# A change to a kernel

A Trainium2 kernel in raw Bass. Each change is traced through the code before it is run; then its result is given, and at the end why.

## The inputs

From the reference program:

~~~python
D_MODEL = 1024
BATCH = 1
SEQ = 512
DEPTH = 1
RET_HEADS = 4
RET_QK_DIM = 128
RET_V_DIM = 256
MLSTM_HEADS = 4
MLSTM_QK_DIM = 128
MLSTM_V_DIM = 256
CONV_WIDTH = 4
CHUNK = 128
ROPE_BASE = 10000.0
N_GROUPS = 4
EXPERTS_PER_GROUP = 8
N_EXPERTS = N_GROUPS * EXPERTS_PER_GROUP
TOP_K = 2
D_EXPERT = 512
MOE_BLOCK = 128
NORM_EPS = 1e-6
RET_QK = RET_HEADS * RET_QK_DIM
RET_V = RET_HEADS * RET_V_DIM
M_QK = MLSTM_HEADS * MLSTM_QK_DIM
M_V = MLSTM_HEADS * MLSTM_V_DIM
IN_SPLITS = (RET_QK, RET_QK, RET_V, RET_V, M_QK, M_QK, M_V, M_V, MLSTM_HEADS, MLSTM_HEADS, D_MODEL, D_MODEL)
D_IN = RET_QK * 2 + RET_V * 2 + M_QK * 2 + M_V * 2 + MLSTM_HEADS * 2 + D_MODEL * 2
kernel_name = "hybrid_retention_mlstm_hmoe"
_drawn_inputs = setup_inputs
def setup_inputs(seed: int = 0) -> dict:
    key = jax.random.key(seed)
    ks = jax.random.split(key, 24)
    L, D = DEPTH, D_MODEL
    def nrm(k, shape, scale):
        return jax.random.normal(k, shape, jnp.float32) * scale
    return {
        "x": nrm(ks[0], (BATCH, SEQ, D), 1.0),
        "norm_mix_w": 1.0 + nrm(ks[1], (L, D), 0.02),
        "w_in": nrm(ks[2], (L, D, D_IN), D ** -0.5),
        "ret_gn_w": 1.0 + nrm(ks[3], (L, RET_V), 0.02),
        "w_ret_branch": nrm(ks[4], (L, RET_V, D), RET_V ** -0.5),
        "mlstm_conv_w": nrm(ks[5], (L, CONV_WIDTH, 1, 2 * M_QK), CONV_WIDTH ** -0.5),
        "mlstm_conv_b": nrm(ks[6], (L, 2 * M_QK), 0.01),
        "b_igate": nrm(ks[7], (L, MLSTM_HEADS), 0.1),
        "b_fgate": jnp.linspace(3.0, 6.0, MLSTM_HEADS, dtype=jnp.float32)[None, :] + nrm(ks[8], (L, MLSTM_HEADS), 0.1),
        "mlstm_gn_w": 1.0 + nrm(ks[9], (L, M_V), 0.02),
        "w_mlstm_branch": nrm(ks[10], (L, M_V, D), M_V ** -0.5),
        "w_out": nrm(ks[11], (L, D, D), D ** -0.5),
        "norm_ffn_w": 1.0 + nrm(ks[12], (L, D), 0.02),
        "w_group": nrm(ks[13], (L, D, N_GROUPS), D ** -0.5),
        "b_group": nrm(ks[14], (L, N_GROUPS), 0.01),
        "w_expert_router": nrm(ks[15], (L, D, N_EXPERTS), D ** -0.5),
        "b_expert_router": nrm(ks[16], (L, N_EXPERTS), 0.01),
        "w_gate": nrm(ks[17], (L, N_EXPERTS, D, D_EXPERT), D ** -0.5),
        "w_up": nrm(ks[18], (L, N_EXPERTS, D, D_EXPERT), D ** -0.5),
        "w_down": nrm(ks[19], (L, N_EXPERTS, D_EXPERT, D), D_EXPERT ** -0.5),
        "norm_final_w": 1.0 + nrm(ks[20], (D,), 0.02),
    }
def setup_inputs(seed=0):
    import zlib
    import numpy as np
    out = dict(_drawn_inputs(seed))
    spreads = {}
    factors = {'ret_gn_w': 16.858,
     'mlstm_conv_b': 4.263,
     'b_igate': 64.0,
     'mlstm_gn_w': 10.724,
     'b_group': 16.979,
     'b_expert_router': 14.912,
     'norm_final_w': 8.726,
     'norm_ffn_w': 5.019}
    for name, (base, spread) in spreads.items():
        noise = np.random.default_rng([zlib.crc32(name.encode()), seed]).standard_normal(out[name].shape)
        drawn = base * np.exp(spread * noise) if base else spread * noise
        out[name] = jnp.asarray(drawn.astype(out[name].dtype))
    for name, factor in factors.items():
        out[name] = (out[name] * factor).astype(out[name].dtype)
    return out
~~~

## The kernel

This version passes the check below. Parts that the changes do not touch are left out, as marked.

~~~python
import concourse.bass as bass
from concourse import mybir
from contextlib import ExitStack
F32 = mybir.dt.float32
F32R = mybir.dt.float32r
F16 = mybir.dt.float16
I32 = mybir.dt.int32
ALU = mybir.AluOpType
ACT = mybir.ActivationFunctionType
AX = mybir.AxisListType
P = 128
T = 512
D = 1024
TT = T // P
# ... lines 15 to 19 left out
NE, NG, EG = 32, 4, 8
FE = 512
KF = FE // P
CAP = 64
# ... lines 24 to 31 left out
B_RQ, B_RK, B_MQ, B_MK, B_RV, B_MV, B_RG, B_GR, B_GM, B_MO, B_WR, B_WM, B_WO = 0, 1, 2, 3, 4, 6, 8, 10, 12, 14, 16, 18, 20
# ... lines 33 to 49 left out
ML_FIRST = ATTENTION[0]
DECAYS = (9, 10, 11, 12)
DECAY_EXPS = (10, 11, 12, 13)
QUERIES = (12, 13, 15, 20)
HALF = P // 2
LEAD = RING - 1
WAKE = 22
MIX_RAW = 3
MOE_RAW = 22
PAIRS = NE // 2
# ... lines 60 to 65 stand in the diff
K_IDENT = 16
K_RMASK = K_IDENT + P
K_NOTYET = K_RMASK + H * P
K_BEFORE = K_NOTYET + P
K_QDEC = K_BEFORE + P
K_COS = K_QDEC + H * P
K_SIN = K_COS + TT * 64
K_SLOT = K_SIN + TT * 64
K_PRIO = K_SLOT + CAP
K_SELH = K_PRIO + NE
# ... lines 76 to 79 left out
def hybrid_block(nc, x, norm_mix_w, w_in, ret_gn_w, w_ret, conv_w, conv_b, b_i, b_f, mlstm_gn_w, w_mlstm, w_out,
                 norm_ffn_w, w_group, b_group, w_router, b_router, w_gate, w_up, w_down, norm_final_w, consts, out):
    ctx = ExitStack()
    with ctx:
# ... lines 84 to 86 left out
        def sem(name):
            return ctx.enter_context(nc.semaphore(name))
# ... lines 89 to 105 left out
        convx = [at(f"convx{s}", k, [P, 4, 3 + T]) for s, k in enumerate((80, 128))]
# ... lines 107 to 110 left out
        rsg = [at(f"rsg{s}", k, [P, 512]) for s, k in enumerate((194 + K_QDEC * 4 / KB, 194 + K_COS * 4 / KB, 194 + K_RMASK * 4 / KB, 44.0625))]
# ... lines 112 to 122 left out
        raw_moe = [at(f"raw_moe{s}", k, [P, 4, 512]) for s, k in
                   enumerate([64, 72, 0, 8, 16, 24, 80, 88, 144.0625, 152.0625, 104, 120, TOP, TOP + 8, 32, 40, 48, 56, 96, 112, 194.5625, 186.0625])]
# ... lines 125 to 129 left out
        raw_mix = [at(f"raw_mix{s}", k, [P, 4, 512]) for s, k in enumerate((144.0625, 152.0625, 160.0625, 56))]
# ... lines 131 to 151 left out
        wrhot = at("wrhot", 184.0625, [P, 2, 2, TT * NE])
# ... lines 153 to 155 left out
        brt = at("brt", 189.3125, [P, 36])
        rt = at("rt", 189.5625, [P, 8, TT * NE])
# ... lines 158 to 176 left out
        stat = small("stat", [P, 4, 16])
# ... lines 178 to 182 left out
        over = Small.top - 2 * P * 4 / KB
        wk = small("wk", [P, 2, P])
        what = at("what", over, [P, 2, TT, NE], F16)
        lg = at("lg", over + 1, [P, TT, 36])
# ... lines 187 to 195 left out
        onesq = small("onesq", [P, P])
        ones16 = at("ones16", Small.top, [P, P], F16)
        before16 = at("before16", Small.top + 0.25, [P, P], F16)
        hot16 = at("hot16", Small.top + 0.5, [P, TT * NE], F16)
        prio = at("prio", Small.top + 0.75, [P, NE])
        rsq = small("rsq", [P, DV])
        assert Small.top <= TOP and base + (TOP + 16) * KB <= nc.sbuf_usable_end, (Small.top, base, nc.sbuf_usable_end)
        pj = ctx.enter_context(nc.psum_tensor("pj", [P, 4, 512], F32))
        cb = ctx.enter_context(nc.psum_tensor("cb", [P, 4, 512], F32))
        x_dram = nc.dram_tensor("x_scratch", [T, D], F32).ap()
# ... lines 206 to 212 stand in the diff
        pair_used = sem("pairs_used")
        full = [sem(f"bank_full{i}") for i in range(4)]
        free = [sem(f"bank_free{i}") for i in range(4)]
        v_own, a_own, p_own = sem("vector_own"), sem("scalar_own"), sem("pool_own")
        sq_ok, var_ok, root_ok = sem("squares"), sem("variance"), sem("root")
        vT, vC, zero_ok = sem("vectors_turned"), sem("vector_columns"), sem("memsets")
        xs_ok = sem("x_scaled")
        at_ok = sem("slots_ready")
        it_ok, wrt_ok = sem("slot_numbers_ready"), sem("router_weights_ready")
        hT_ps, hTh_ok, hTl_ok = sem("h_turned"), sem("h_heads"), sem("h_tails")
        gwh_ok, gwl_ok, g_ps, grow_a = sem("gate_w_then_h_sum_heads"), sem("gate_w_then_h_sum_tails"), sem("gates_in_psum"), sem("gate_rows_copied")
        f_abs, f_log, grow_ok, gtiny, gcol_ok = (sem(n) for n in (
            "forget_abs", "forget_log", "gate_rows_ready", "gate_columns_in_psum", "gate_columns_ready"))
        gex_in, gex_ok = sem("gate_exponents"), sem("gate_exps")
        gd_out, gb_in, gmix_ok, dt_in, dt_ok, wint_ok = (sem(n) for n in (
            "G_in_dram_then_third_weight_sums_in", "G_broadcast_in", "G_by_head", "decay_exponents", "decay_ready", "inter_weight_ready"))
        rope_ok, rqT_ps, rqT_ok, rkT_ps, rkT_ok = (sem(n) for n in (
            "rotated_then_h_sums", "rq_turned", "rqT_ready", "rk_turned", "rkT_ready"))
        r_s, r_st, r_o, r_out, r_R = (sem(n) for n in ("ret_scores", "ret_masked", "ret_products", "ret_out", "ret_state"))
        conv_a, conv_v, conv_s, mqk_ok, wq_ok = (sem(n) for n in (
            "conv_first_tap", "conv_taps", "conv_sigmoid", "mqk_ready", "weighted_q_ready"))
        m_s, m_st, m_wk, m_o, m_rc, m_C, m_h = (sem(n) for n in (
            "ml_scores", "ml_weighted", "ml_keys", "ml_products", "ml_denominator", "ml_state", "ml_out"))
        gs_ok, ret_ok, mo_v, hm_ok = sem("gate_sigmoids"), sem("ret_gated"), sem("ml_gated"), sem("ml_normed")
        sum_ok = sem("weight_sums_ready")
# ... lines 238 to 244 stand in the diff
        gat, ww_ok, wt_ps, wt_ok, tok_c, now_ok = (sem(n) for n in (
            "gathered", "weights_by_expert", "weights_in_psum", "weight_table_ready", "token_column", "pair_columns"))
        xT_ps, xT_ok, first_used = sem("pair_x_turned"), sem("pair_x_copied"), sem("first_chunks_used")
        g_f, u_f, y_f = sem("gate_full"), sem("up_full"), [sem("y_full_left"), sem("y_full_right")]
        sg_ok, h_ok, ht_ps, hf_ok = (sem(n) for n in ("gate_silu", "inner_ready", "inner_turned", "inner_copied"))
        yh_ok, yl_ok, oh_ok, c_ps, c_add = (sem(n) for n in ("y_heads", "y_tails", "token_hot", "combined", "combined_added"))
        fc_ps, fadd, fin_ok, out_in = (sem(n) for n in ("last_combined", "last_added", "out_ready", "out_stored"))
        past = sem("past_waits")
        block = ctx.enter_context(nc.Block())
        def chunk_of(m):
            n, k = divmod(m, PAIR_CHUNKS)
            return n, k // 4, k % 4 // 2, k % 2
# ... lines 257 to 260 left out
        def place(m):
            return m if m < GUEST else m - 1
        def chunk_at(q):
            return q if q < GUEST else q + 1
        def weights_of(m):
            return guest if m == GUEST else raw_moe[place(m) % MOE_RAW]
        def wait_chunk_used(eng, r, m):
            n, kind, half, a = chunk_of(m)
            if half == 0:
                eng.wait_ge(first_used, r * (6 * PAIRS) + 6 * n + 2 * kind + 2)
            else:
                eng.wait_ge((g_f, u_f, y_f[1])[kind], r * (2 * PAIRS) + 2 * n + 2)
# ... lines 273 to 345 left out
            return rsg[tile][:, :] if FAST[p] == B_RG else msg[:, tile, :]
        def bank_view(p, k):
            return pj[:, k, :].rearrange("p (c n) -> p c n", c=2) if FAST[p] in (B_GR, B_GM, B_MV) else pj[:, k, :]
        def ret_step(n):
            return n % 8 // 2, 2 * (n // 8) + n % 2
        def states_by(n):
            return 6 * (n // 8) + min(n % 8 + 1, 6)
        def mix_k(m):
            return m if m < KD else KD + (m - 4) % KD
        def wait_chunk(eng, r, m):
# ... lines 356 to 361 stand in the diff
        @block.sync
        def _(sp):
            def x_tile(t):
                sp.dma_start(xt[:, t, :], x[0][t * P:(t + 1) * P, :]).then_inc(x_in[t], 16)
            def mix_chunk(n):
                b, half = divmod(n, 2)
                if b < B_WR:
                    w, c0 = w_in[0], IN_COLS[b]
                else:
                    w, c0 = (w_ret, w_mlstm, w_out)[(b - B_WR) // 2][0], 512 * (b % 2)
# ... lines 372 to 375 left out
                elif m >= MIX_RAW:
                    sp.wait_ge(wl_ok, entry(B_WR, 0) + 2 * (m - MIX_RAW) + 2)
                elif m == 1:
# ... lines 379 to 381 left out
                sp.dma_start(raw_mix[slot_of(n)][:, :, :],
                             w[512 * half:512 * (half + 1), c0:c0 + 512].rearrange("(k p) n -> p k n", p=P))\
# ... lines 384 to 428 left out
            for n in range(2 * B_WR, 2 * BLOCKS):
                if n == 2 * B_WM + 2:
                    sp.wait_ge(tr_ps, 2 * KD)
                    sp.dma_start(x2[:, :, :], x[0].rearrange("(t p) d -> p t d", p=P)).then_inc(xr_in, 16)
                    for a in range(2):
                        rows = slice(512 * a, 512 * (a + 1))
                        sp.dma_start(wrt[:, 4 * a:4 * a + 4, 0:NG], w_group[0][rows, :].rearrange("(p k) n -> p k n", k=4)).then_inc(br_in, 16)
                        sp.dma_start(wrt[:, 4 * a:4 * a + 4, NG:36], w_router[0][rows, :].rearrange("(p k) n -> p k n", k=4)).then_inc(br_in, 16)
                        sp.dma_start(nwc[:, 4 * a:4 * a + 4], norm_ffn_w[0][rows].rearrange("(p k) -> p k", k=4)).then_inc(br_in, 16)
                    sp.dma_start(brt[:, 0:NG], b_group[0:1, :].to_broadcast([P, NG])).then_inc(br_in, 16)
                    sp.dma_start(brt[:, NG:36], b_router[0:1, :].to_broadcast([P, NE])).then_inc(br_in, 16)
                mix_chunk(n)
            def moe_chunk(m, r, used):
                n, kind, half, a = chunk_of(m)
                e, q = 2 * n + a, place(m)
                landed = c_in if m == GUEST else moe_in[q % MOE_RAW]
                if used:
                    if m == GUEST:
                        sp.wait_ge(c_add, r * (8 * PAIRS) + 2)
                    elif q >= MOE_RAW:
                        wait_chunk_used(sp, r, chunk_at(q - MOE_RAW))
                    else:
                        wait_chunk_used(sp, r - 1, chunk_at((R_CHUNKS - 2 - q) // MOE_RAW * MOE_RAW + q))
                    sp.sem_inc(past, 1)
                if kind == 2:
                    sp.dma_start(weights_of(m)[:, :, :].rearrange("p (f c) n -> p f (c n)", f=2),
                                 w_down[0][e].rearrange("(a p f) n -> p a f n", a=2, f=2)[:, half, :, :]).then_inc(landed, 16)
# ... lines 456 to 463 stand in the diff
            sp.wait_ge(it_ok, 1)
            moe_chunk(21, 0, False)
            sp.wait_ge(tr_ps, KD)
            moe_chunk(0, 0, False)
            moe_chunk(1, 0, False)
            sp.wait_ge(full[3], full_of(3, B_WO - 1))
            for m in (2, 3, 5, 6):
                moe_chunk(m, 0, False)
            sp.wait_ge(mgl_ok, KD)
            moe_chunk(7, 0, False)
# ... lines 474 to 497 left out
            for n, (t, cols) in enumerate(((0, slice(0, D)), (1, slice(0, D)), (2, slice(0, D)), (3, slice(0, 512)), (3, slice(512, D)))):
# ... lines 499 to 502 left out
        def _(pe):
            def turn(o, i, k=P):
                return nc.tensor.transpose(o, i, kc[0:k, K_IDENT:K_IDENT + k])
            def wake(n):
                for _ in range(n):
                    nc.tensor.matmul(pj[:, 3, 0:P], onesq[:, :], onesq[:, :], start=True, stop=True)
            pe.wait_ge(zero_ok, 1)
            wake(WAKE)
# ... lines 511 to 523 left out
            def mix_half(b, j, half, ah, al):
                s = entry(b, j) % RING
                if half == 0:
                    pe.wait_ge(wl_ok, entry(b, j) + 1)
                if b == 0:
                    pe.wait_ge(hTl_ok, KD * half + 2 * j + 2)
                for i in (2 * half, 2 * half + 1):
# ... lines 531 to 533 left out
                    for kk in range(2):
# ... lines 535 to 539 left out
                        for n, (lhsT, rhs) in enumerate(ops):
# ... lines 541 to 543 left out
                    elif i == 3:
                        m.then_inc(pair_used, 1)
            def ret_scores(i):
# ... lines 547 to 551 left out
                elif i >= 2:
# ... lines 553 to 566 left out
            def ml_scores(i):
# ... lines 568 to 573 left out
                elif i >= 2:
# ... lines 575 to 592 left out
            def turn_out(n):
# ... lines 594 to 596 left out
                elif n >= 4:
# ... lines 598 to 621 left out
            def block_of(b):
                act = (hTh, hTl) if b < B_WR else (retTh, retTl) if b < B_WM else (mixTh, mixTl) if b < B_WO else (mrgTh, mrgTl)
                if b == B_RK:
                    pe.wait_ge(gwl_ok, 2)
                    for k in range(KD):
                        for n, a_ in enumerate((hTh, hTl)):
# ... lines 628 to 672 left out
            def product_half(p, u, s):
# ... lines 674 to 677 left out
                elif u in (U_T1, U_22):
# ... lines 679 to 685 left out
                for v in range(2):
# ... lines 687 to 689 left out
                    for kk in range(2):
                        k = 2 * v + kk
                        for c in range(2 if columns else 1):
# ... lines 693 to 701 left out
                            for n, (lhsT, rhs) in enumerate(ops):
# ... lines 703 to 706 left out
                    elif s == 1:
# ... lines 708 to 730 left out
            def turn_stream(t):
                pe.wait_ge(free[t], free_of(t, BLOCKS - 1))
                for half in range(2):
                    bank = cb[:, 2 * t + half, :] if t < 2 else pj[:, 2 * t + half - TT, :]
                    for k in range(4):
                        m = turn(bank[:, k * P:(k + 1) * P], x2[:, t, 512 * half + k:512 * (half + 1):4])
                    m.then_inc(h2T_ps, 1)
            def logits(u):
# ... lines 739 to 741 left out
                for kk in range(KD // 2):
                    for a in range(2):
                        m = nc.tensor.matmul(cb[a * HALF:(a + 1) * HALF, u, cols], wrt[:, 2 * kk + a, :], h2T[:, 2 * kk + a, cols],
                                             start=kk == 0, stop=kk == KD // 2 - 1)
                        if kk == KD // 2 - 1:
                            m.then_inc(lgT_ps, 1)
            def logit_rows(u):
                pe.wait_ge(lgT_ok, u + 1)
# ... lines 750 to 760 left out
            def stay_awake(n):
                for _ in range(n):
                    nc.tensor.matmul(pj[:, 3, :], kc[:, K_IDENT:K_IDENT + P], x2[:, 0, 0:512], start=True, stop=True)
            stay_awake(6)
            pe.wait_ge(hot_in, 1)
            for t in range(TT + 1):
                for t2 in range(min(t + 1, TT)):
                    m = nc.tensor.matmul(cb[:, 1, t * NE:(t + 1) * NE], (before16 if t2 == t else ones16)[:, :], hot16[:, t2 * NE:(t2 + 1) * NE],
# ... lines 769 to 777 left out
            def gate_or_up(r, n, up, half, first=False):
                N, m = r * PAIRS + n, PAIR_CHUNKS * n + 4 * up + 2 * half
                if not up:
                    pe.wait_ge(xT_ok, N * 2 + (half + 1))
                if half == 0 and not first:
                    pe.wait_ge((sg_ok, h_ok)[up], N)
                wait_chunk(pe, r, m)
                wait_chunk(pe, r, m + 1)
                pe.sem_inc(past, 1)
                for k in range(4):
                    for a in range(2):
                        mm = nc.tensor.matmul(pj[a * CAP:(a + 1) * CAP, up, :], xT[:, 4 * half + k, a * CAP:(a + 1) * CAP],
# ... lines 790 to 795 stand in the diff
                    first = 256 * (f // 2) + f % 2
                    m = turn(cb[:, 1, f * P:(f + 1) * P], sg[:, first:first + 255:2])
                m.then_inc(ht_ps, 1)
            def down(r, n, half, first=False):
                N, m = r * PAIRS + n, PAIR_CHUNKS * n + 8 + 2 * half
                if half == 0:
                    pe.wait_ge(hf_ok, N + 1)
                    if not first:
                        pe.wait_ge(yl_ok, N * 2)
                wait_chunk(pe, r, m)
                wait_chunk(pe, r, m + 1)
                pe.sem_inc(past, 1)
                for n4 in range(4):
                    f, c = (n4 // 2, n4 % 2) if half == 0 else (n4 % 2, n4 // 2)
                    for a in range(2):
                        mm = nc.tensor.matmul(pj[a * CAP:(a + 1) * CAP, 2 + c, :], hf[:, 2 * half + f, a * CAP:(a + 1) * CAP],
                                              weights_of(m + a)[:, 2 * f + c, :], start=half == 0 and f == 0, stop=half == 1 and f == 1)
                        if f == 1 and half == 1:
                            mm.then_inc(y_f[c], 1)
                        elif f == 1 and c == 1:
                            mm.then_inc(first_used, 1)
# ... lines 817 to 829 left out
            def last_pair(r):
                n = PAIRS - 1
                N = r * PAIRS + n
# ... lines 833 to 843 left out
            def token_table(r):
                pe.wait_ge(hot_ok, r + 1)
                for n in range(2 * TT):
                    for a in range(2):
                        m = nc.tensor.matmul(cb[a * CAP:(a + 1) * CAP, 2, 0:PAIRS], at16[:, n // TT, n % TT, :], what[:, n // TT, n % TT, a:NE:2],
# ... lines 849 to 851 left out
            def slot_table(r):
# ... lines 853 to 855 left out
                for n in range(2 * TT):
                    k, t = divmod(n, TT)
                    for a in range(2):
                        m = nc.tensor.matmul(cb[a * CAP:(a + 1) * CAP, 3, 0:NE], at_slot[:, k, t, :], wrhot[:, k, :, t * NE + a:(t + 1) * NE:2],
# ... lines 860 to 862 left out
            def first_gate(r):
                turn_x(r * PAIRS, 0)
                turn_x(r * PAIRS, 1)
                for half in range(2):
                    gate_or_up(r, 0, 0, half, first=True)
            def all_pairs(r):
                N0 = r * PAIRS
                for half in range(2):
                    gate_or_up(r, 0, 1, half, first=True)
                turn_x(N0 + 1, 0)
                turn_h(N0)
                down(r, 0, 0, first=True)
                turn_x(N0 + 1, 1)
                down(r, 0, 1, first=True)
                def pair(n):
                    N = N0 + n
# ... lines 879 to 894 left out
            def last_sum(N):
# ... lines 896 to 898 left out
                pe.wait_ge(c_add, N * 8 + 2)
                pe.wait_ge(oh_ok, N + 1)
                stream(2)
                for g in range(8):
                    if g < 2:
                        pe.wait_ge(yl_ok, N * 2 + (g + 1))
                        pe.sem_inc(past, 1)
                    if g == 4:
                        stream(3)
                    t, c = divmod(g, 2)
# ... lines 909 to 917 stand in the diff
            with pe.If(most < CAP + 1):
                all_pairs(0)
                last_sum(PAIRS - 1)
            with pe.Else():
                with pe.Fori(1, ROUNDS, 1) as r:
                    with pe.If(most > r * CAP):
                        all_pairs(r - 1)
                        combine(r * PAIRS - 1, range(8))
                        token_table(r)
                        slot_table(r)
# ... lines 928 to 933 left out
        def _(act):
            chain = [0]
            def own(ins):
                chain[0] += 1
                ins.then_inc(a_own, 1)
                act.wait_ge(a_own, chain[0])
# ... lines 940 to 944 left out
            def root(n, width, c=0):
                act.wait_ge(var_ok, n + 1)
                nc.scalar.activation(stat[:, 1, c:c + width], stat[:, 0, c:c + width], ACT.Sqrt).then_inc(root_ok, 1)
# ... lines 948 to 955 left out
            def x_square(t):
                act.wait_ge(x_in[t], 16)
# ... lines 958 to 1196 left out
            for u in range(2):
                act.wait_ge(lgT_ps, 2 * u + 2)
                nc.scalar.activation(lgT[:, 256 * u:256 * (u + 1)], cb[:, u, 256 * u:256 * (u + 1)], ACT.Copy).then_inc(lgT_ok, 1)
            nc.scalar.activation(xg[:, :], onesq[:, 0:1].to_broadcast([P, D]), ACT.Copy, scale=0.0).then_inc(zero_ok, 1)
            act.wait_ge(e1_in, 1)
            nc.scalar.activation(rt[:, 5, 0:TT * NG], rt[:, 5, 0:TT * NG], ACT.Exp).then_inc(e1_ok, 1)
            act.wait_ge(e2_in, 1)
            nc.scalar.activation(rt[:, 6, 0:TT], rt[:, 6, 0:TT], ACT.Exp).then_inc(e2_ok, 1)
            def pair(N, last=False, first=False):
# ... lines 1206 to 1208 left out
                if last:
                    nc.scalar.activation(stat[:, 1, 0:TT], stat[:, 0, 0:TT], ACT.Sqrt)
                act.wait_ge(ht_ps, N + 1)
                nc.scalar.activation(hf[:, :, :].rearrange("p f n -> p (f n)"), cb[:, 1, :], ACT.Copy).then_inc(hf_ok, 1)
                if not first:
# ... lines 1214 to 1217 left out
            def all_pairs(r):
                N0 = r * PAIRS
                pair(N0, first=True)
# ... lines 1221 to 1228 left out
            nc.scalar.activation(stat[:, 1, 0:TT], onesq[:, 0:TT], ACT.Silu)
# ... lines 1230 to 1232 left out
            def final_square(t):
                act.wait_ge(*((fadd, 2 * t + 2) if t < 2 else (fc_ps, 2 * t + 2)))
                out_of_use = raw_moe[MOE_RAW - 1 - t // 2][:, 2 * (t % 2):2 * (t % 2) + 2, :]
# ... lines 1236 to 1245 left out
        def _(dve):
            chain = [0]
            def own(ins):
                chain[0] += 1
                ins.then_inc(v_own, 1)
                dve.wait_ge(v_own, chain[0])
            V = nc.vector
            def mix_tail(q):
                dve.wait_ge(wh_ok, q + 1)
                V.tensor_tensor(wl[:, q % RING, :, :], entry_source(q),
                                wh[:, q % RING, :, :].bitcast(F32), ALU.subtract).then_inc(wl_ok, 1)
            def variance(squares, width, dim, c=0):
                V.tensor_scalar(stat[:, 0, c:c + width], squares, 1.0 / dim, EPS, ALU.mult, ALU.add).then_inc(var_ok, 1)
            def inverse_root(n, width, c=0):
                v, s, y, z = (stat[:, a, c:c + width] for a in range(4))
# ... lines 1261 to 1265 left out
                own(V.scalar_tensor_tensor(y, z, 1.5, y, ALU.add, ALU.mult))
# ... lines 1267 to 1269 left out
            def x_scaled(u):
                dve.wait_ge(sq_ok, 2 * u + 2)
                rstd(u, ssq[:, 2 * u:2 * u + 2], 2, D, 2 * u)
                for t in (2 * u, 2 * u + 1):
                    V.tensor_scalar(xs0[:, t, :], xt[:, t, :], stat[:, 2, t:t + 1], None, ALU.mult).then_inc(xs_ok, 1)
            def h_tails(u, ks):
                for k in ks:
                    dve.wait_ge(hTh_ok, KD * u + k // 2 * 2 + 2)
                    part = slice(256 * u, 256 * (u + 1))
                    V.scalar_tensor_tensor(hTl[:, k, part], turned_bank(u, k), vcol[:, k:k + 1], hTh[:, k, part].bitcast(F32),
                                           ALU.mult, ALU.subtract).then_inc(hTl_ok, 1)
# ... lines 1281 to 1292 left out
            for a in range(2):
                dve.wait_ge(gwh_ok, a + 1)
                V.tensor_tensor(wgh[:, :, 64 + 32 * a:64 + 32 * a + H], wgr[:, :, H * a:H * a + H], wgh[:, :, 32 * a:32 * a + H].bitcast(F32), ALU.subtract).then_inc(gwl_ok, 1)
# ... lines 1296 to 1303 left out
            def ret_state(i):
# ... lines 1305 to 1310 left out
                else:
                    V.scalar_tensor_tensor(Rst[:, h, :], Rst[:, h, :], GAMMA[h] ** P, cb[:, 2 + i % 2, 0:DV], ALU.mult, ALU.add).then_inc(r_R, 1)
# ... lines 1313 to 1316 left out
            def ml_state(i):
# ... lines 1318 to 1327 left out
                elif c < TT - 1:
                    V.scalar_tensor_tensor(Cst[:, h, :], Cst[:, h, :], gex[:, 2, i:i + 1], cb[:, 2 + i % 2, P:P + DA], ALU.mult, ALU.add).then_inc(m_C, 1)
            def merged_tail(ct):
                dve.wait_ge(mgh_ok, ct + 1)
                V.tensor_tensor(mrgTl[:, ct, :], mrg[:, ct, :], mrgTh[:, ct, :].bitcast(F32), ALU.subtract).then_inc(mgl_ok, 1)
            def out_tail(n):
                dve.wait_ge(tr_h, n + 1)
                k = mix_k(n)
                V.scalar_tensor_tensor((retTl, mixTl)[k // KD][:, k % KD, :], cb[:, n % 4, :], vcol[:, 8 + k:9 + k],
                                       (retTh, mixTh)[k // KD][:, k % KD, :].bitcast(F32), ALU.mult, ALU.subtract).then_inc(tr_l, 1)
            def forget_sums():
                dve.wait_ge(f_log, 1)
                own(V.scalar_tensor_tensor(grow[:, 1, :], grow[:, 1, :], 0.0, grow[:, 2, :], ALU.min, ALU.subtract))
                for c in range(TT):
                    cs = slice(c * P, (c + 1) * P)
                    m = V.tensor_tensor_scan(grow[:, 2, cs], onesq[0:H, :], grow[:, 1, cs], 0.0, ALU.mult, ALU.add)
                own(m)
                own(V.tensor_tensor(grow[:, 3, :], grow[:, 0, :], grow[:, 2, :], ALU.subtract))
                own(V.memset(mprev[:, 0:1], 0.0))
            def running_max(c):
                cs, end = slice(c * P, (c + 1) * P), (c + 1) * P - 1
                own(V.tensor_tensor_scan(grow[:, 4, cs], grow[:, 3, cs], grow[:, 3, cs], mprev[:, c:c + 1], ALU.max, ALU.max))
                m = V.tensor_tensor(mprev[:, c + 1:c + 2], grow[:, 2, end:end + 1], grow[:, 4, end:end + 1], ALU.add)
# ... lines 1351 to 1354 left out
            def by_head():
                mask = selh[:, 0:H * P:P].unsqueeze(2).to_broadcast([H, H, TT])
                for a, v in enumerate((mprev[:, 0:TT], grow[:, 4, P - 1:T:P])):
                    m = V.tensor_tensor(gmix[:, a, :, :], v.unsqueeze(1).to_broadcast([H, H, TT]), mask, ALU.mult)
                m.then_inc(gmix_ok, 1)
            def gate_exponents():
# ... lines 1361 to 1364 left out
                V.scalar_tensor_tensor(gex[:, 0, :], gcol[:, 1, :], -1.0, gcol[:, 2, :], ALU.mult, ALU.subtract)
                V.tensor_tensor(gex[:, 1, :].rearrange("p (c h) -> p c h", h=H), gcol[:, 0, :].rearrange("p (c h) -> p c h", h=H), last, ALU.subtract)
                V.tensor_tensor(gex[:, 2, :].rearrange("p (c h) -> p c h", h=H), gcol[:, 3, :].rearrange("p (h c) -> p c h", h=H), last, ALU.subtract).then_inc(gex_in, 1)
            def part_tail(n):
# ... lines 1369 to 1372 left out
                V.tensor_tensor(dst[:, :, :], src[:, :, :], head[:, :, :].bitcast(F32), ALU.subtract).then_inc(gwl_ok, 1)
            def weight_sum(p, n, v):
# ... lines 1375 to 1386 left out
                V.tensor_tensor(t, t, quadrant_place(p, term)[:, ks, :], ALU.add).then_inc(sum_ok, 1)
# ... lines 1388 to 1399 left out
            def evict_block(p):
                for i in range(4):
# ... lines 1402 to 1413 left out
                    if p in (B_WO, B_WO + 1):
                        half = slice(512 * (p - B_WO), 512 * (p - B_WO + 1))
# ... lines 1416 to 1418 left out
                        V.tensor_tensor(x2[:, i, half], pj[:, i, :], x2[:, i, half], ALU.add).then_inc(free[i], 1)
                if p in (B_WM, B_WM + 1):
                    for i in range(4):
                        ct = 4 * (p - B_WM) + i
                        dve.wait_ge(free[i], free_of(i, p))
                        V.tensor_tensor(mrg[:, ct, :], mrg[:, ct, :], sgm[:, ct, :], ALU.add).then_inc(mg_ok, 1)
# ... lines 1425 to 1427 left out
            def ml_normed(half, n):
                dve.wait_ge(sq_ok, TT * (n + 2))
                rstd(3 + n, ssq[:, 8 * half:8 * half + 8], 8, DV)
                for t in range(TT):
                    for a in range(2):
                        hv = mva[:, t, 2 * half + a, 0:DV]
                        m = V.tensor_scalar(hv, hv, stat[:, 2, 4 * a + t:4 * a + t + 1], None, ALU.mult)
                m.then_inc(hm_ok, 1)
            def block_of(b):
                if b == B_WM + 1:
                    own(V.memset(ones16[:, :], 1.0))
                    own(V.tensor_copy(before16[:, :], kc[:, K_BEFORE:K_BEFORE + P]))
                    own(V.tensor_copy(prio[:, :], kc[:, K_PRIO:K_PRIO + NE]))
                    V.tensor_copy(iot[:, :], kc[:, K_SLOT:K_SLOT + CAP]).then_inc(it_ok, 1)
                if b == B_WO + 1:
                    dve.wait_ge(br_in, 128)
                    V.tensor_tensor(wrt[:, :, 0:36], wrt[:, :, 0:36], nwc[:, :].unsqueeze(2).to_broadcast([P, KD, 36]), ALU.mult)
                    V.memset(wrt[:, :, 36:HALF], 0.0)
                    V.tensor_tensor(fold[:, :], kc[:, K_IDENT:K_IDENT + HALF], kc[:, K_IDENT + HALF:K_IDENT + P], ALU.add).then_inc(wrt_ok, 1)
                if b == B_MQ:
                    dve.wait_ge(grow_a, 4)
                    own(V.scalar_tensor_tensor(grow[:, 1, :], grow[:, 1, :], bif[:, 1:2], grow[:, 3, :], ALU.add, ALU.add))
                    V.scalar_tensor_tensor(grow[:, 2, :], grow[:, 1, :], -1.0, grow[:, 1, :], ALU.mult, ALU.max).then_inc(f_abs, 1)
                    own(V.tensor_tensor(grow[:, 0, :], grow[:, 0, :], grow[:, 4, :], ALU.add))
                for j in range(4):
# ... lines 1453 to 1475 left out
                    if b in (B_MQ + 1, B_MK + 1):
# ... lines 1477 to 1479 left out
                        for tap in range(3):
                            m = V.scalar_tensor_tensor(dst, convx[n // 4][:, j, tap:tap + T], vcol[:, 32 + 8 * tap + n:33 + 8 * tap + n], dst, ALU.mult, ALU.add)
# ... lines 1482 to 1498 left out
            def decays(j):
                if j == 0:
                    dve.wait_ge(gb_in, 16)
                for c in range(TT):
                    m = V.scalar_tensor_tensor(dT[:, j, c * P:(c + 1) * P], gbc[:, j, c * P:(c + 1) * P], gcol[:, 0, 4 * c + j:4 * c + j + 1],
                                               kc[:, K_NOTYET:K_NOTYET + P], ALU.subtract, ALU.add)
# ... lines 1505 to 1510 left out
            def upper_left(p, s):
# ... lines 1512 to 1514 left out
                V.tensor_tensor(h, bank_view(p, 2 + s), h, ALU.add).then_inc(free[2 + s], 1)
            def upper_right(p, s):
                dve.wait_ge(free[s], F0 + 4 * p + 2)
                h = home(p, 0, 1, s)
                V.tensor_tensor(h, bank_view(p, 2 + s), h, ALU.subtract).then_inc(free[2 + s], 1)
            def lower_right(p, s):
# ... lines 1521 to 1523 left out
                V.tensor_tensor(h, h, bank_view(p, s), ALU.subtract).then_inc(free[s], 1)
# ... lines 1525 to 1531 left out
            def fast_half(p, u, s):
# ... lines 1533 to 1563 left out
                if x == 24:
                    inverse_root(2, 16)
                    V.tensor_copy(rret[:, :], stat[:, 2, :])
# ... lines 1567 to 1597 left out
                block_of(b)
            evict_block(BLOCKS - 1)
            for t in range(TT):
                dve.wait_ge(h2T_ps, 2 * t + 1)
                bank = cb[:, 2 * t, :] if t < 2 else pj[:, 2 * t - TT, :]
                V.tensor_copy(h2T[:, 0:4, t * P:(t + 1) * P], bank.rearrange("p (k n) -> p k n", k=4)).then_inc(h2T_v, 1)
            dve.wait_ge(sq_ok, 4 * TT)
            rstd(5, ssq[:, 0:TT], TT, D)
            dve.wait_ge(lg_ps, 2)
            def tiles(a, n):
# ... lines 1608 to 1624 stand in the diff
                                tiles(3, NG).unsqueeze(3).to_broadcast([P, TT, NG, EG]), ALU.add))
            m1, m2 = rt[:, 7, 8:8 + TT], rt[:, 7, 16:16 + TT]
            own(V.reduce_max(m1, el, AX.X))
# ... lines 1628 to 1636 stand in the diff
            ppos = cb[:, 1, 0:TT * NE].rearrange("p (t e) -> p t e", e=NE)
            for k in range(2):
                m = V.tensor_tensor(tiles(3 + k, NE), ppos, tiles(1 + k, NE), ALU.mult)
            own(m)
            for k in range(2):
                m = V.reduce_sum(pos[:, k, :], tiles(3 + k, NE), AX.X)
            own(m)
            def weights():
                dve.wait_ge(e1_ok, 1)
                gw, ee, dd = rt[:, 7, 24:24 + TT], rt[:, 6, 0:TT], rt[:, 7, 32:32 + TT]
                for k in range(2):
                    V.tensor_tensor(wrhot[:, k, 1, :].rearrange("p (t n) -> p t n", n=NE), tiles(1 + k, NE),
                                    stat[:, 2, 0:TT].unsqueeze(2).to_broadcast([P, TT, NE]), ALU.mult)
                own(V.reduce_sum(gw, tiles(5, NG), AX.X))
                dve.wait_ge(e2_ok, 1)
                own(V.tensor_scalar(dd, ee, 1.0, None, ALU.add))
# ... lines 1653 to 1655 left out
                for k in range(2):
                    m = V.tensor_tensor(wrhot[:, k, 0, :].rearrange("p (t n) -> p t n", n=NE), tiles(1 + k, NE),
                                        slotw[:, k, :].unsqueeze(2).to_broadcast([P, TT, NE]), ALU.mult)
                m.then_inc(ww_ok, 1)
            dve.sem_inc(c_add, 2)
            def add(N, groups):
                for g in groups:
# ... lines 1663 to 1665 left out
                    V.tensor_tensor(part, part, cb[:, 2 + g % 2, :], ALU.add).then_inc(c_add, 1)
            def x_copy(N, part):
                dve.wait_ge(xT_ps, N * 2 + (part + 1))
                ks = slice(4 * part, 4 * part + 4)
                V.tensor_tensor(xT[:, ks, :], cb[:, part, :].rearrange("p (k n) -> p k n", k=4), nwc[:, ks].unsqueeze(2).to_broadcast([P, 4, P]),
                                ALU.mult).then_inc(xT_ok, 1)
            def pair(N, last=False, bare=False):
                if last:
                    add(N - 1, range(0, 2))
                dve.wait_ge(now_ok, N + 1)
                if not bare:
                    add(N - 1, range(2, 6) if last else range(0, 2))
# ... lines 1678 to 1682 left out
                if not bare and not last:
                    add(N - 1, range(2, 4))
                if not last:
                    x_copy(N + 1, 1)
                if not bare:
                    add(N - 1, range(6, 8) if last else range(4, 8))
                V.tensor_scalar(hot[:, :], irow[:, :], now[:, 0:1], None, ALU.is_equal).then_inc(oh_ok, 1)
                for c in range(2):
                    dve.wait_ge(yh_ok, N * 2 + (c + 1))
                    V.scalar_tensor_tensor(yl[:, c * 512:(c + 1) * 512], pj[:, 2 + c, :], now[:, 1:2], yh[:, c * 512:(c + 1) * 512].bitcast(F32),
                                           ALU.mult, ALU.subtract).then_inc(yl_ok, 1)
            def tables(r):
                N0 = r * PAIRS
                if not isinstance(r, int):
                    dve.wait_ge(it_ok, r)
                    V.tensor_scalar(iot[:, :], iot[:, :], float(CAP), None, ALU.add).then_inc(it_ok, 1)
# ... lines 1699 to 1701 left out
                where = pos[:, :, :].rearrange("p k t -> p (k t)").unsqueeze(2).to_broadcast([P, 2 * TT, CAP])
                slots = iot[:, :].unsqueeze(1).to_broadcast([P, 2 * TT, CAP])
                V.tensor_tensor(at16[:, :, :, :].rearrange("p k t s -> p (k t) s"), where, slots, ALU.is_equal).then_inc(hot_ok, 1)
                if isinstance(r, int):
                    own(V.reduce_max(rt[:, 7, 40:41], cb[:, 1, TT * NE:(TT + 1) * NE], AX.X))
                    V.tensor_copy(cnt[:, 0:1], rt[0:1, 7, 40:41]).then_inc(cnt_ok, 1)
                dve.wait_ge(tab_ps, r * 2 + 2)
                V.tensor_scalar(tok_tab[:, :], cb[:, 2, 0:PAIRS], float(NO_TOKEN), None, ALU.add).then_inc(tab_ok, 1)
                if isinstance(r, int):
                    own(V.tensor_scalar(rt[0:1, 7, 48:48 + ROUNDS - 1], kc[0:1, K_LIMIT:K_LIMIT + ROUNDS - 1], rt[0:1, 7, 40:41], None, ALU.is_lt))
                    own(V.reduce_sum(rt[0:1, 7, 41:42], rt[0:1, 7, 48:48 + ROUNDS - 1], AX.X))
                    V.tensor_copy(cnt[:, 1:2], rt[0:1, 7, 41:42]).then_inc(cnt_ok, 1)
                V.tensor_tensor(at_slot[:, :, :, :].rearrange("p k t s -> p (k t) s"), where, slots, ALU.is_equal).then_inc(at_ok, 1)
                if isinstance(r, int):
                    weights()
                V.tensor_scalar(slot_tab[:, :, 0], cb[:, 2, 0:PAIRS], float(NO_TOKEN), None, ALU.add)
                x_copy(N0, 0)
                x_copy(N0, 1)
            def all_pairs(r):
                N0 = r * PAIRS
                dve.wait_ge(wt_ps, r * 2 + 2)
                V.tensor_copy(slot_tab[:, :, 1:3].rearrange("p n c -> p c n"), cb[:, 3, 0:NE].rearrange("p (c n) -> p c n", c=2)).then_inc(wt_ok, 1)
# ... lines 1724 to 1730 left out
            with dve.Fori(1, ROUNDS, 1) as r:
                with dve.If(most > r * CAP):
                    all_pairs(r - 1)
                    add(r * PAIRS - 1, range(8))
# ... lines 1735 to 1737 left out
            for g in range(4):
# ... lines 1739 to 1741 left out
                V.tensor_tensor(part, part, final_banks(t)[:, c, :], ALU.add).then_inc(fadd, 1)
            def scaled(t, src, cols):
                V.scalar_tensor_tensor(x2[:, t, cols], src, stat[:, 2, t:t + 1], wfin[:, cols], ALU.mult, ALU.mult).then_inc(fin_ok, 1)
# ... lines 1745 to 1760 left out
        def _(pool):
# ... lines 1762 to 1767 left out
            def own(ins):
                chain[0] += 1
                ins.then_inc(p_own, 1)
                pool.wait_ge(p_own, chain[0])
            def rotate(t, src, done):
# ... lines 1773 to 1775 left out
                cos = kc[:, K_COS + 64 * t:K_COS + 64 * (t + 1)].unsqueeze(1)
                sin = kc[:, K_SIN + 64 * t:K_SIN + 64 * (t + 1)].unsqueeze(1).to_broadcast([P, H, 64])
                a_ = rtmp[:, 0, :].rearrange("p (h a d) -> p h a d", h=H, a=2)
                b_ = rtmp[:, 1, :].rearrange("p (h a d) -> p h a d", h=H, a=2)
                nc.gpsimd.tensor_tensor(rtmp[:, 0, :].rearrange("p (g d) -> p g d", d=64), src[:, t, :].rearrange("p (g d) -> p g d", d=64),
                                cos.to_broadcast([P, 2 * H, 64]), ALU.mult)
                nc.gpsimd.tensor_tensor(b_[:, :, 0, :], xx[:, :, 1, :], sin, ALU.mult)
                own(nc.gpsimd.tensor_tensor(b_[:, :, 1, :], xx[:, :, 0, :], sin, ALU.mult))
                nc.gpsimd.tensor_tensor(xx[:, :, 0, :], a_[:, :, 0, :], b_[:, :, 0, :], ALU.subtract)
                last = nc.gpsimd.tensor_tensor(xx[:, :, 1, :], a_[:, :, 1, :], b_[:, :, 1, :], ALU.add)
# ... lines 1786 to 1790 left out
            for t in range(TT):
# ... lines 1792 to 1794 left out
                nc.gpsimd.tensor_tensor(kk, kk, kc[:, K_KDEC:K_KDEC + H].unsqueeze(2).to_broadcast([P, H, DK]), ALU.mult).then_inc(rope_ok, 1)
# ... lines 1796 to 1798 left out
            pool.dma_start(gbc[:, :, :], g_dram.to_broadcast([P, H, T])).then_inc(gb_in, 16)
# ... lines 1800 to 1802 left out
            def combined(dst, first, terms):
                for n, (term, op) in enumerate(terms):
                    for k in range(4):
                        m = G.tensor_tensor(dst[:, k, :], (dst if n else first)[:, k, :], term[:, k, :].bitcast(F32), op)
# ... lines 1807 to 1812 left out
            combined(first21f, hTh[:, low, upper].bitcast(F32),
                     ((hTh[:, high, upper], ALU.subtract), (hTl[:, low, upper], ALU.add), (hTl[:, high, upper], ALU.subtract)))
            pool.wait_ge(rope_ok, 2 * TT + 1)
            combined(secondf, first21f, ((hTh[:, low, lower], ALU.subtract), (hTl[:, low, lower], ALU.subtract)))
            pool.wait_ge(rope_ok, 2 * TT + 2)
            combined(fourthf, secondf, ((hTh[:, high, lower], ALU.add), (hTl[:, high, lower], ALU.add)))
            combined(thirdf, hTh[:, low, lower].bitcast(F32),
                     ((hTh[:, low, upper], ALU.subtract), (hTl[:, low, lower], ALU.add), (hTl[:, low, upper], ALU.subtract)))
            for p in range(len(FAST)):
# ... lines 1822 to 1824 left out
                for v in range(2):
                    pool.wait_ge(gd_out, 16 + 16 * (2 * p + v))
                    pool.dma_start(raw_mix[role(p, U_T3)][:, 2 * v:2 * v + 2, :],
                                   w_in[0][512 + 256 * v:768 + 256 * v, c0:c0 + 512].rearrange("(k p) n -> p k n", p=P),
                                   accum_op=ALU.add).then_inc(gd_out, 16)
            pool.wait_ge(st_in, 16 * TT)
            pool.wait_ge(zero_ok, 4)
            def gather(N, n, copies=0, first=False):
                if not first:
                    pool.wait_ge(xT_ps, N * 2)
                pool.sem_inc(past, 1)
                if isinstance(n, int):
# ... lines 1837 to 1844 left out
            def columns(N, n, first=False):
                if not first:
                    pool.wait_ge(yl_ok, N * 2)
                pool.sem_inc(past, 1)
                col = slice(n, n + 1) if isinstance(n, int) else bass.ds(n, 1)
                pool.tensor_copy(now[:, :].unsqueeze(1), slot_tab[:, col, :]).then_inc(now_ok, 1)
            def first_gather(r):
                pool.wait_ge(tab_ok, r + 1)
                gather(r * PAIRS, 0, first=True)
            def all_pairs(r):
# ... lines 1855 to 1857 left out
                columns(N0, 0, first=True)
# ... lines 1859 to 1874 left out
            pool.dma_start(wfin[:, :], norm_final_w.rearrange("(a d) -> a d", a=1).to_broadcast([P, D])).then_inc(wf_in, 16)
def constants():
# ... lines 1877 to 1896 left out
    k[:, K_PRIO:K_PRIO + NE] = NE - np.arange(NE)
# ... lines 1898 to 1900 left out
_INS = ['x', 'norm_mix_w', 'w_in', 'ret_gn_w', 'w_ret_branch', 'mlstm_conv_w', 'mlstm_conv_b', 'b_igate', 'b_fgate',
        'mlstm_gn_w', 'w_mlstm_branch', 'w_out', 'norm_ffn_w', 'w_group', 'b_group', 'w_expert_router',
        'b_expert_router', 'w_gate', 'w_up', 'w_down', 'norm_final_w']
def kernel(**inputs):
# ... lines 1905 to 1910 left out
    for name in _INS:
        a = _np.ascontiguousarray(inputs[name])
        arrays[f"in_{name}_dram"] = a
        args.append(nc.dram_tensor(f"in_{name}_dram", a.shape, _mybir.dt.from_np(a.dtype), kind="ExternalInput").ap())
    arrays["in_consts_dram"] = constants()
    args.append(nc.dram_tensor("in_consts_dram", arrays["in_consts_dram"].shape, F32, kind="ExternalInput").ap())
    args.append(nc.dram_tensor("out_0_dram", (1, T, D), F32, kind="ExternalOutput").ap())
# ... lines 1918 to 1920 left out
~~~

## The check

Each version is built for the chip and then run in the instruction-level simulator with its race detector on. The run must end, and the outputs must be finite and agree with the reference within bounds. A version can fail by a data race, a semaphore race, a deadlock, NaN or inf, wrong values, a read of memory that it has not written, or a refusal by the build. The simulator fills memory that was never written with NaN and refuses most reads of bytes that still belong to an earlier tile.

## Change 1, to the kernel above

~~~diff
--- before.py
+++ after.py
@@ -60,6 +60,7 @@
 PAIR_CHUNKS = 12
 R_CHUNKS = PAIR_CHUNKS * PAIRS
 GUEST = 4
+HALVED = (MOE_RAW + 1, MOE_RAW + 2)
 K_KDEC = 0
 K_TOK = K_KDEC + H
 K_LIMIT = K_TOK + TT
@@ -206,7 +207,7 @@
         g_dram = nc.dram_tensor("g_scratch", [1, H, T], F32).ap()
         c_in, v_in, wg_in, br_in, xr_in, wf_in, st_in = (sem(n) for n in (
             "consts_then_guest_in", "vectors_in", "gate_w_then_fourth_place_in", "router_weights_then_token_row_in", "identity_then_x_again_in", "final_row_in", "stream_in_dram"))
-        x_in = [sem(f"x_in{t}") for t in range(TT)]
+        x_in = [sem(f"x_in{t}" + "_then_first_halves_in" * (t == 0)) for t in range(TT)]
         raw_in = [sem(f"raw_in{s}") for s in range(MIX_RAW)] + [wg_in]
         moe_in = [sem(f"moe_in{s}") for s in range(MOE_RAW)]
         wh_ok, wl_ok = sem("heads_ready"), sem("tails_ready")
@@ -238,7 +239,7 @@
         tr_ps, tr_h, tr_l = sem("out_turned"), sem("out_heads"), sem("out_tails")
         mg_ok, mgh_ok, mgl_ok = sem("merged"), sem("merged_heads"), sem("merged_tails")
         h2T_ps, h2T_v, h2T_a = (sem(n) for n in ("stream_turned", "turned_by_vector", "turned_by_scalar"))
-        lgT_ps, lgT_ok = sem("logit_columns"), sem("logit_columns_copied")
+        lgT_ps, lgT_ok = sem("logit_columns_then_first_halves_used"), sem("logit_columns_copied")
         lg_ps, e1_in, e1_ok, e2_in, e2_ok, hot_in, pos_ps, hot_ok, tab_ps, tab_ok, cnt_ok = (sem(n) for n in (
             "logits", "group_exponents", "group_exps", "expert_exponents", "expert_exps", "routed", "positions",
             "one_hot_ready", "table_in_psum", "table_ready", "largest_count_then_rounds_ready"))
@@ -356,6 +357,8 @@
             if m == GUEST:
                 eng.wait_ge(c_in, r * 16 + 64)
                 return
+            if m in HALVED:
+                eng.wait_ge(x_in[0], 48)
             s = place(m) % MOE_RAW
             loads = (R_CHUNKS - 2 - s) // MOE_RAW + 1
             eng.wait_ge(moe_in[s], r * (16 * loads) + 16 * (place(m) // MOE_RAW + 1))
@@ -456,8 +459,24 @@
                 else:
                     sp.dma_start(weights_of(m)[:, :, :],
                                  (w_gate, w_up)[kind][0][e].rearrange("(a p k) n -> p a k n", a=2, k=4)[:, half, :, :]).then_inc(landed, 16)
+            def halved_chunks():
+                def half_of(m, f):
+                    n, kind, half, a = chunk_of(m)
+                    e, w = 2 * n + a, weights_of(m)[:, 2 * f:2 * f + 2, :]
+                    if kind == 2:
+                        return sp.dma_start(w.rearrange("p c n -> p (c n)"),
+                                            w_down[0][e].rearrange("(a p f) n -> p a f n", a=2, f=2)[:, half, f, :])
+                    return sp.dma_start(w, (w_gate, w_up)[kind][0][e].rearrange("(a p k) n -> p a k n", a=2, k=4)[:, half, 2 * f:2 * f + 2, :])
+                for a, m in enumerate(HALVED):
+                    sp.wait_ge(lgT_ps, a + 3)
+                    half_of(m, 0).then_inc(x_in[0], 16)
+                sp.wait_ge(first_used, 2)
+                for m in HALVED:
+                    half_of(m, 1).then_inc(moe_in[place(m) % MOE_RAW], 16)
             def round_chunks(r):
-                for m in range(MOE_RAW + 1 if isinstance(r, int) else 0, R_CHUNKS):
+                if isinstance(r, int):
+                    halved_chunks()
+                for m in range(HALVED[1] + 1 if isinstance(r, int) else 0, R_CHUNKS):
                     moe_chunk(m, r, True)
             moe_chunk(13, 0, False)
             moe_chunk(14, 0, False)
@@ -790,6 +809,8 @@
                                               weights_of(m + a)[:, k, :], start=half == 0 and k == 0, stop=half == 1 and k == 3)
                         if k == 3:
                             mm.then_inc((g_f, u_f)[up] if half else first_used, 1)
+                        elif k == 1 and first and not up and half == 0 and isinstance(r, int):
+                            mm.then_inc(lgT_ps, 1)
             def turn_h(N):
                 pe.wait_ge(h_ok, N + 1)
                 for f in range(KF):
@@ -909,9 +930,9 @@
                     product(final_banks(t)[:, c, :], g, t < 2).then_inc(fc_ps, 1)
             stay_awake(1)
             token_table(0)
-            stay_awake(3)
+            stay_awake(2)
             slot_table(0)
-            stay_awake(2)
+            wake(2)
             first_gate(0)
             pe.wait_ge(cnt_ok, 1)
             most = pe.value_load(cnt[0:1, 0:1], min_val=0, max_val=T)
@@ -1608,17 +1629,17 @@
                 return rt[:, a, 0:TT * n].rearrange("p (t n) -> p t n", n=n)
             def first_best(score, best, n, a_, b_):
                 x_, y_ = tiles(a_, n), rt[:, b_, 0:TT]
-                own(V.tensor_tensor(x_, score, best.unsqueeze(2).to_broadcast([P, TT, n]), ALU.is_equal))
-                own(V.tensor_tensor(x_, x_, prio[:, NE - n:NE].unsqueeze(1).to_broadcast([P, TT, n]), ALU.mult))
+                for t in range(TT):
+                    m = V.scalar_tensor_tensor(x_[:, t, :], score[:, t, :], best[:, t:t + 1], prio[:, NE - n:NE], ALU.is_equal, ALU.mult)
+                own(m)
                 own(V.reduce_max(y_, x_, AX.X))
                 own(V.tensor_tensor(x_, x_, y_.unsqueeze(2).to_broadcast([P, TT, n]), ALU.is_equal))
-            own(V.tensor_tensor(lg[:, :, :], cb[:, 2, 0:TT * 36].rearrange("p (t n) -> p t n", n=36),
-                                stat[:, 2, 0:TT].unsqueeze(2).to_broadcast([P, TT, 36]), ALU.mult))
-            own(V.tensor_tensor(lg[:, :, :], lg[:, :, :], brt[:, :].unsqueeze(1).to_broadcast([P, TT, 36]), ALU.add))
+            for t in range(TT):
+                m = V.scalar_tensor_tensor(lg[:, t, :], cb[:, 2, t * 36:(t + 1) * 36], stat[:, 2, t:t + 1], brt[:, :], ALU.mult, ALU.add)
+            own(m)
             gl, el = lg[:, :, 0:NG], lg[:, :, NG:36]
             gmax = rt[:, 7, 0:TT]
             own(V.reduce_max(gmax, gl, AX.X))
-            V.tensor_tensor(tiles(5, NG), gl, gmax.unsqueeze(2).to_broadcast([P, TT, NG]), ALU.subtract).then_inc(e1_in, 1)
             first_best(gl, gmax, NG, 3, 4)
             own(V.tensor_scalar(tiles(3, NG), tiles(3, NG), -1.0, BIG, ALU.add, ALU.mult))
             own(V.tensor_tensor(el.rearrange("p t (g e) -> p t g e", g=NG), el.rearrange("p t (g e) -> p t g e", g=NG),
@@ -1628,9 +1649,10 @@
             first_best(el, m1, NE, 1, 4)
             own(V.scalar_tensor_tensor(el, tiles(1, NE), -2 * BIG, el, ALU.mult, ALU.add))
             own(V.reduce_max(m2, el, AX.X))
-            V.tensor_tensor(rt[:, 6, 0:TT], m2, m1, ALU.subtract).then_inc(e2_in, 1)
             first_best(el, m2, NE, 2, 4)
             V.tensor_tensor(hot16[:, :], rt[:, 1, :], rt[:, 2, :], ALU.add).then_inc(hot_in, 1)
+            V.tensor_tensor(tiles(5, NG), gl, gmax.unsqueeze(2).to_broadcast([P, TT, NG]), ALU.subtract).then_inc(e1_in, 1)
+            V.tensor_tensor(rt[:, 6, 0:TT], m2, m1, ALU.subtract).then_inc(e2_in, 1)
             for k in range(2):
                 V.tensor_tensor(what[:, k, :, :], tiles(1 + k, NE), kc[:, K_TOK:K_TOK + TT].unsqueeze(2).to_broadcast([P, TT, NE]), ALU.mult)
             dve.wait_ge(pos_ps, 1)
~~~

### Trace

1. The hunks, in order.
   - `HALVED = (23, 24)`, since `MOE_RAW` is 22.
   - `x_in[0]` and `lgT_ps` get longer names, and so second uses.
   - `wait_chunk` adds `eng.wait_ge(x_in[0], 48)` for chunks 23 and 24.
   - `halved_chunks` on the sync queue loads those two chunks in halves into `raw_moe` slots, on `x_in[0]` and `moe_in`. `round_chunks` then starts at 25.
   - `gate_or_up` increments `lgT_ps` at `k == 1`.
   - The tensor queue swaps one `stay_awake(3)` for 2 and `stay_awake(2)` for `wake(2)`, which touches `pj` bank 3.
   - The vector queue fuses pairs of operations into `scalar_tensor_tensor` loops over `lg`, `cb` bank 2, `prio` and `rt`. The `e1_in` and `e2_in` producers move after `hot_in`.

2. Slots of the halved chunks. `place(23)` is 22 and `place(24)` is 23, so the slots are 0 and 1. Their earlier tenants are chunks 0 and 1 (`place(0)=0`, `place(1)=1`), loaded by `moe_chunk(0, 0, False)` and `moe_chunk(1, 0, False)`. `chunk_of(0)` is (0,0,0,0) and `chunk_of(1)` is (0,0,0,1): gate weights of pair 0, half 0, the two experts. They are read by `gate_or_up(r, 0, 0, half, first=True)` with half 0, from `first_gate(0)`.
   The old loop waited in `wait_chunk_used` for `first_used` at 6*0 + 2*0 + 2 = 2, that is, for both chunks' `k == 3` matmuls.

3. Do the split loads cover the same bytes in the same layout? `chunk_of(23)` is (1,2,1,1), a down chunk. The whole load maps `"p (f c) n -> p f (c n)"`, so f=0 fills entries 0 and 1 and f=1 fills 2 and 3. `half_of` takes `2 * f:2 * f + 2` and the source `[:, half, f, :]`, 1024 elements per partition on both sides. `chunk_of(24)` is (2,0,0,0), where k rows `2f:2f+2` go to the same entries. The layout agrees.

4. Does the landing count hold? `x_in[0]` gets 16 from `x_tile(0)` and 16 from each first half: 48. The reader asks for 48, the full total, so no partial completion can meet it. The earlier `act.wait_ge(x_in[t], 16)` precedes everything that leads to the router, so the first halves cannot be in flight at that point. The second halves add 16 to `moe_in[0]` and `moe_in[1]`, as the whole chunks did. `wait_chunk` asks 16 * (22 // 22 + 1) = 32 for both. This closes.

5. Is the reuse of the slot's first half ordered after its last reader? The new producer is
   `elif k == 1 and first and not up and half == 0 and isinstance(r, int): mm.then_inc(lgT_ps, 1)`.
   In `first_gate(0)` it fires once for a=0 and once for a=1, after entries 0 and 1 of each chunk are read. The consumer is `sp.wait_ge(lgT_ps, a + 3)`, so 3 for chunk 23 and 4 for chunk 24. The waits are right only if `lgT_ps` stands at 2 before the gate.

6. Value of `lgT_ps` before the gate. In `logits(u)`, `for kk in range(KD // 2)` encloses `for a in range(2)`, and `if kk == KD // 2 - 1: m.then_inc(lgT_ps, 1)` lies inside the `a` loop. One call gives two increments.
   The scalar queue runs `for u in range(2): act.wait_ge(lgT_ps, 2 * u + 2)`, so it needs 2 and then 4. The calls of `logits` are left out, but the second wait settles the count: `logit_rows(u)` waits `lgT_ok` at `u + 1`, so the count must be at least 4 for the second row block to be made. That block feeds `lg_ps`, the routing, `hot_in` and the tables.
   The tensor queue waits for `hot_in` before its position sums, and `token_table(0)`, `slot_table(0)` and `first_gate(0)` come later. Therefore `lgT_ps` is already 4 when the gate starts, and the gate's own increments take it to 5 and 6.

7. Consequence. Both waits, 3 and 4, are met by `logits(1)`. They say nothing about the gate's matmuls. The sync queue may then issue `half_of(23, 0)` into `raw_moe0[:, 0:2, :]` and `half_of(24, 0)` into `raw_moe1[:, 0:2, :]` while chunks 0 and 1 have not been read. The reads are the moving operands `weights_of(m + a)[:, k, :]` for k = 0 and 1.
   Does another wait on the sync queue supply the order? The lines between `moe_chunk(14, 0, False)` and the call of `round_chunks` are partly left out. Those load initial chunks, among them the ones whose slots overlap `rt` and the constants. Chunk 22 goes to slot 21 at 186.0625, over `rt`, so some wait for the routing tables is likely there. Such a wait concerns the vector queue's `weights()`, whose `ww_ok` precedes the gate, and would not order the gate's reads. The printed `sp.wait_ge(first_used, 2)` stands after the first halves are issued, so it protects only entries 2 and 3.

8. Could this be a semaphore race instead? All increments of `lgT_ps` come from matmuls on the tensor queue, and the Trainium skill states that matmuls start and complete in program order. The third and fourth increments are always those of `logits(1)`. The waits are well defined but too low. What stays unordered is the memory: a DMA write against a matmul read of the same SBUF bytes.

9. Is there a hang? `lgT_ps` reaches 6, beyond what is waited for. `first_used` reaches 2 after half 0 of the gate, whose inputs chunks 0 and 1 landed earlier. The two dropped `sp.sem_inc(past, 1)` matter only if `past` is waited for, and no printed line does so. No cycle appears.

10. The vector hunks. `scalar_tensor_tensor` with `best[:, t:t + 1]` as a per-partition scalar computes (score == best) * prio, the same result as before. The logits form (cb * stat) + `brt` has one PSUM tensor input, `cb` bank 2, which meets the limit of one. `own(m)` waits for the last of four instructions on one queue, so the other three are earlier in it. The writes of the four are disjoint rows. This closes as far as the order of starts goes; the next step covers completion.

11. Step 10 leaned on queue order. The skill describes VectorE as strict FIFO, and says that the next operation does not start until the pipe empties unless it is not held. The last instruction's completion is followed by a semaphore wait and then a further instruction, so the three earlier ones are at least one intervening operation behind, except for the third, which has the fourth between. What is enough here is the wait for the last instruction's completion, which on a strict FIFO queue covers the three earlier ones.

12. The moved exponents. `tiles(5, NG)` reads `gl`, columns 0 to 3 of `lg`. The later writes go to `el`, columns 4 to 35, and `gmax` at `rt[:, 7, 0:4]` is not rewritten. `m1` and `m2` are at columns 8 and 16 and also stay. `weights()` still waits for `e1_ok` and `e2_ok`. The scalar queue waits for `e1_in` then `e2_in`, the order in which they are issued.

13. `wake(2)` writes `pj` bank 3 columns 0 to 127 with `onesq`, already used by the opening `wake(WAKE)`. The scalar queue's write of `xg` only reads `onesq`. The previous `stay_awake` wrote the same bank at the same place, and both are on the tensor queue.

14. Weighing. One fault is found: the thresholds 3 and 4 stand two below the values 5 and 6 that the gate gives, so the loads into slots 0 and 1 are not ordered after the reads of chunks 0 and 1. A schedule where the load lands early would also give wrong gate values, but the missing order is there on every schedule and the race detector meets it first. The forecast is a data race in SBUF on `raw_moe0` and `raw_moe1`.

Verdict before the run: it fails with a data race (chance of passing: 4 in 100).

### Result

The version failed with a data race.

~~~text
RaceCondition: Single-core race (core 0)
WRITE(raw_moe0_86) without proper synchronization with prior op WRITE(raw_moe0_86) that updates moe_in0 to 16, but this WRITE only waited on moe_in0 >= 0. Both are SDMA packets (numbered per (queue, engine) ring, over the whole run, in the order their producers registered them): prior is packets on HWDGE queue of SP (qSPDynamicHW) engines 0,1,2,3,4,5,6,7,8,9,10,11,12,13,14,15 (#66 on engine 0); current is packets on HWDGE queue of SP (qSPDynamicHW) engines 0,1,2,3,4,5,6,7,8,9,10,11,12,13,14,15 (#91 on engine 0): same ring (engine 0), but no packet from #66 up to (not including) #91 carries DMB [cut]
Prior Instruction I-295 :  SP DMACopy wait:S[out_turned]>=8 out=[dt.float32@raw_moe0_86_set:[[2048, 128], [1, 2048]]] in=[dt.float32@in_w_gate_dram_set:[[2048, 128], [1, 2048]]] queue=qSPDynamicHW mode=Copy oob_is_err=True cce_op=AluOpType.bypass single_packet=False ant_dge_precooked=True  update:S[moe_in0]+=16
Current Instruction I-332 :  SP DMACopy wait:S[logit_columns_then_first_halves_used]>=3 out=[dt.float32@raw_moe0_86_set:[[2048, 128], [1, 1024]]] in=[dt.float32@in_w_down_dram_set+1835008:[[2048, 128], [1, 1024]]] queue=qSPDynamicHW mode=Copy oob_is_err=True cce_op=AluOpType.bypass single_packet=False ant_dge_precooked=True  update:S[x_in0_then_first_halves_in]+=16
~~~

## Trying a fix

Steps 6 and 7 already found this. The message's I-332 is the first half of chunk 23, waiting for count 3; I-295 loaded chunk 0. Four logit increments precede the gate, so its two matmuls give counts 5 and 6. The cut message leaves that unchanged; the offset must rise by two.

~~~diff
--- before.py
+++ after.py
@@ -469,5 +469,5 @@
                     return sp.dma_start(w, (w_gate, w_up)[kind][0][e].rearrange("(a p k) n -> p a k n", a=2, k=4)[:, half, 2 * f:2 * f + 2, :])
                 for a, m in enumerate(HALVED):
-                    sp.wait_ge(lgT_ps, a + 3)
+                    sp.wait_ge(lgT_ps, a + 5)
                     half_of(m, 0).then_inc(x_in[0], 16)
                 sp.wait_ge(first_used, 2)
~~~

Counts 5 and 6 come from matmuls issued after the tensor queue waited for chunks 0 and 1 on moe_in, so each first half follows both the earlier write and the reads. Second halves keep the first_used wait. The count never exceeds 6, so an unseen extra condition in the logits or gate could cause a hang; the scalar waits 2 and 4 argue against it. Hidden faults in the vector changes remain a small risk. Chance of passing: 90 in 100.

The patched version passed the check.

The run confirms the counts 5 and 6 for the simulator; the patched version was not run on a chip. The patch cures the fault and keeps the halved loads, giving up only the too-early start of the first halves. The hang that the forecast feared did not occur. The vector hunks and `wake(2)` passed together with the rest, and no run tested them alone.

## Why change 1 failed

The deciding rule comes from the Trainium skill's DMA page: a DMA is ordered after an earlier one by waiting for that one's full completion count, and sharing a queue is not enough. Before the change, `wait_chunk_used` waited for `first_used` at 2, from matmuls that follow `wait_chunk`. A chip could be harmed (not run): a half landing before `first_gate(0)` replaces gate weights with others.

The trace in hindsight. Steps 5 to 7 decided it, and the patched version bears out their count.

Step 8 does not fit the reported pair: it names "a DMA write against a matmul read", while the message names two DMA writes. Steps 7 and 14 likewise name only the reads and miss the landing of chunk 0; the same low wait leaves both open.

Step 13 is inexact in "the same bank at the same place": `stay_awake` writes `pj[:, 3, :]`, 512 columns, and `wake` writes the first 128 of them. Step 11 is inexact in "except for the third": the fourth instruction stands between the third and the reader, so the third is no exception.

Step 7's talk of waits before `round_chunks` and of `ww_ok` rested on left-out lines. The patched version settles the doubts of steps 9 to 13 for the simulator only.

To carry over. When a semaphore gets a second use, count every increment of its first use, inner loops included, before setting the new threshold; and when a DMA reuses a slot, check that its wait implies both the earlier load's landing and its last read.
